# A change to a kernel

A Trainium2 kernel in Tile for eight cores. Each change is traced through the code before it is run; then its result is given, and at the end why.

## The inputs

From the reference program:

~~~python
D_MODEL = 1024
BATCH = 1
SEQ = 1024
DEPTH = 1
SB_HEADS = 8
SB_HEAD_DIM = 128
SB_WIDTH = SB_HEADS * SB_HEAD_DIM
SB_BLOCK = 128
GDN_HEADS = 8
GDN_HEAD_DIM = 128
GDN_WIDTH = GDN_HEADS * GDN_HEAD_DIM
GDN_CONV = 4
GDN_CHUNK = 64
PEER_HEADS = 8
PEER_N_KEYS = 128
PEER_N_EXPERTS = PEER_N_KEYS * PEER_N_KEYS
PEER_D_KEY = 256
PEER_HALF = PEER_D_KEY // 2
PEER_TOPK = 16
PEER_TOKEN_BLOCK = 128
IN_WIDTH = 3 * SB_WIDTH + 3 * GDN_WIDTH + GDN_WIDTH + 2 * GDN_HEADS + 2 * D_MODEL
EPS = 1e-6
kernel_name = "hybrid_stickbreak_gdn_peer_block"
_drawn_inputs = setup_float32
def setup_float32(seed: int = 0) -> dict:
    key = jax.random.key(0)
    ks = jax.random.split(key, 20)
    f32 = jnp.float32
    nrm = lambda k, shape, scale: jax.random.normal(k, shape, f32) * scale
    gain = lambda k, shape: 1.0 + 0.02 * jax.random.normal(k, shape, f32)
    dt = jnp.exp(jax.random.uniform(ks[7], (DEPTH, GDN_HEADS), f32, np.log(1e-3), np.log(1e-1)))
    return {
        "x": jax.random.normal(ks[0], (BATCH, SEQ, D_MODEL), f32),
        "mix_norm_w": gain(ks[1], (DEPTH, D_MODEL)),
        "w_in": nrm(ks[2], (DEPTH, D_MODEL, IN_WIDTH), D_MODEL ** -0.5),
        "sb_q_norm_w": gain(ks[3], (DEPTH, SB_HEAD_DIM)),
        "sb_k_norm_w": gain(ks[4], (DEPTH, SB_HEAD_DIM)),
        "gdn_conv_w": nrm(ks[5], (DEPTH, GDN_CONV, 3 * GDN_WIDTH), GDN_CONV ** -0.5),
        "gdn_a_log": jnp.log(jax.random.uniform(ks[6], (DEPTH, GDN_HEADS), f32, 1.0, 16.0)),
        "gdn_dt_bias": dt + jnp.log(-jnp.expm1(-dt)),
        "gdn_out_norm_w": gain(ks[8], (DEPTH, GDN_HEAD_DIM)),
        "w_branch_sb": nrm(ks[9], (DEPTH, SB_WIDTH, D_MODEL), SB_WIDTH ** -0.5),
        "w_branch_gdn": nrm(ks[10], (DEPTH, GDN_WIDTH, D_MODEL), GDN_WIDTH ** -0.5),
        "w_out": nrm(ks[11], (DEPTH, D_MODEL, D_MODEL), D_MODEL ** -0.5),
        "ffn_norm_w": gain(ks[12], (DEPTH, D_MODEL)),
        "peer_w_q": nrm(ks[13], (DEPTH, D_MODEL, PEER_HEADS * PEER_D_KEY), D_MODEL ** -0.5),
        "peer_keys1": nrm(ks[14], (DEPTH, PEER_HEADS, PEER_N_KEYS, PEER_HALF), PEER_HALF ** -0.5),
        "peer_keys2": nrm(ks[15], (DEPTH, PEER_HEADS, PEER_N_KEYS, PEER_HALF), PEER_HALF ** -0.5),
        "peer_u": nrm(ks[16], (DEPTH, PEER_N_EXPERTS, D_MODEL), D_MODEL ** -0.5),
        "peer_v": nrm(ks[17], (DEPTH, PEER_N_EXPERTS, D_MODEL), PEER_TOPK ** -0.5),
    }
def setup_float32(seed=0):
    import zlib
    import numpy as np
    out = dict(_drawn_inputs(seed))
    spreads = {}
    factors = {'mix_norm_w': 2.896,
     'sb_q_norm_w': 7.777,
     'sb_k_norm_w': 7.49,
     'gdn_out_norm_w': 4.96,
     'ffn_norm_w': 24.874}
    for name, (base, spread) in spreads.items():
        noise = np.random.default_rng([zlib.crc32(name.encode()), seed]).standard_normal(out[name].shape)
        drawn = base * np.exp(spread * noise) if base else spread * noise
        out[name] = __import__('jax').numpy.asarray(drawn.astype(out[name].dtype))
    for name, factor in factors.items():
        out[name] = (out[name] * factor).astype(out[name].dtype)
    return out
def setup_inputs():
    return {k: jnp.asarray(v).astype(jnp.bfloat16) for k, v in setup_float32(0).items()}
~~~

## The kernel

This version passes the check below. Parts that the changes do not touch are left out, as marked.

~~~python
import numpy as np
import ml_dtypes
import concourse.bass as bass
import concourse.tile as tile
from concourse import mybir
from contextlib import ExitStack
F32 = mybir.dt.float32
F32R = mybir.dt.float32r
BF = mybir.dt.bfloat16
I32 = mybir.dt.int32
U32 = mybir.dt.uint32
A = mybir.ActivationFunctionType
ALU = mybir.AluOpType
AX = mybir.AxisListType
ET = mybir.EngineType
S = 1024
D = 1024
P = 128
C = 128
NCH = 8
EPS = 1e-6
GROUPS = [list(range(8))]
HYPER = [(0, 1, 16), (1, 1, 8), (2, 1, 5), (3, 1, 4), (4, 1, 3), (5, 3, 2), (8, 8, 1)]
NCAND = 50
LNEXP = "natural_log_exp_and_others"
def input_shard_spec():
    ax = ("core_a", "core_b", "hbm")
    return {
        "gdn_a_log": (None, ax),
        "gdn_dt_bias": (None, ax),
        "peer_u": (None, ax, None),
        "peer_v": (None, ax, None),
    }
def _consts():
    j = np.arange(P)[:, None]
    i = np.arange(P)[None, :]
    out = [np.eye(P), (j == 0) * np.ones((P, P)), (j == 64) * np.ones((P, P)), (i >= j) * 1.0,
           np.where(j > i, -1.0, 0.0), -np.ones((P, P)), (i > j) * 1.0, np.ones((P, P))]
    for lev in range(7):
        s = 1 << lev
        out.append(((i // (2 * s) == j // (2 * s)) & ((i // s) % 2 == 1) & ((j // s) % 2 == 0)) * 1.0)
    return np.stack(out, 1).astype(ml_dtypes.bfloat16)
class Region:
    def __init__(self, mem, lo, hi):
        self.mem, self.at, self.hi, self.rings = mem, lo * 1024, hi * 1024, {}
    def take(self, shape, dt):
        n = int(np.prod(shape[1:])) * (2 if dt == BF else 4)
        o = self.at
        self.at = (o + n + 31) // 32 * 32
        assert self.at <= self.hi, (self.at, self.hi)
        return o
    def tile(self, shape, dt, name, tag=None, ring=1):
        key = tag or name
        if key not in self.rings:
            self.rings[key] = [[self.take(shape, dt) for _ in range(ring)], 0]
        r = self.rings[key]
        o = r[0][r[1] % len(r[0])]
        r[1] += 1
        return self.mem.tile(shape, dt, name=name, tag=f"{name}_{o}", offset=o)
def kernel(tc, ins, outs, dbg=None):
# ... lines 61 to 63 left out
    def dump(name, ap):
        if dbg is not None and name in dbg:
            nc.gpsimd.dma_start(out=dbg[name][tuple(slice(None) for _ in ap.shape)], in_=ap)
    with ExitStack() as top:
        mem = top.enter_context(tc.sbuf_pool(name="mem", bufs=1))
        ps = top.enter_context(tc.psum_pool(name="ps", bufs=8))
        R = lambda lo, hi: Region(mem, lo, hi)
        def bank(dt=F32, n=512):
            return ps.tile([P, n], dt, name="bk", tag="bk")
        def exchange(dst, src, **kw):
            with tc.collective(replica_groups=GROUPS, shared_outs=[dst], sems=1) as cc:
                (sem,) = cc.sems
                inc = cc.remote_dma_broadcast_einops(dst, src, remote_sem=sem, **kw)
                cc.wait_inc(sem, 16, acquire=[dst])
        H = lambda hf: slice(hf * 512, hf * 512 + 512)
# ... lines 79 to 83 left out
        XR = R(152, 198)
        WSC = R(126, 152)
        cst = nc.inline_tensor(_consts())
        cb = P0.tile([P, 15, P], BF, "cb")
        nc.sync.dma_start(out=cb[:, 0:1, :], in_=cst[:, 0:1, :])
        smr, smr2 = P0.tile([32, P], BF, "smr"), P0.tile([32, P], BF, "smr2")
        rows = lambda name: ins[name][0, :].rearrange("(k p) -> k p", p=P)
        ab16 = P0.tile([P, 8, 16], BF, "ab16")
        ad_r = P0.tile([P, 2], BF, "ad_r")
        xr = [XR.tile([P, D], BF, f"xr{t}") for t in range(8)]
        raws = {}
        order = [4096, 3072, 5120, 0, 1024, 2048, 6144]
        def load_w(off):
            raw = WSC.tile([P, 8, P], BF, "wraw", ring=3)
            nc.sync.dma_start(out=raw[:], in_=ins["w_in"][0, :, bass.ds(pid * P + off, P)].rearrange("(k p) c -> p k c", p=P))
            return raw
# ... lines 100 to 120 left out
        cf = P0.tile([P, 4, P], F32, "cf")
        selr = P0.tile([P, 2, P], F32R, "selr")
        onesr = P0.tile([P, P], F32R, "onesr")
        nonesr = P0.tile([P, P], F32R, "nonesr")
# ... lines 125 to 127 left out
        eps = P0.tile([P, 1], F32, "eps")
        one = P0.tile([P, 1], F32, "one")
        nc.vector.memset(eps[:], EPS)
        nc.vector.memset(one[:], 1.0)
        nega = P0.tile([P, 1], F32, "nega")
        xoT = P0.tile([P, 8, P], BF, "xoT")
        sgT = WD.tile([P, 16, P], F32, "sgT")
        recvo = WD.tile([P, 8, P], BF, "recvo")
        recvg = WD.tile([P, 8, 2, P], BF, "recvg")
        qn = PR.tile([P, S], F32R, "qn")
        kn = PR.tile([P, S], F32R, "kn")
        vn = PR.tile([P, 8, P], BF, "vn")
        gqk = PR.tile([P, NCH, 2, C], F32R, "gqk")
        gv = PR.tile([P, S], F32, "gv")
        zr = PR.tile([P, S], F32, "zr")
        gc = PR.tile([P, S], F32, "gc")
        beta = PR.tile([P, S], F32, "beta")
        nc.scalar.preload_act_table_set(LNEXP)
        XT = R(94, 126)
        xT = XT.tile([P, 8, S], F32R, "xT")
        LG = R(62, 94)
        MS = R(198, 206)
        ssq = P0.tile([P, 8], F32, "ssq")
        rs = P0.tile([P, 8], F32, "rs")
        rsb = MS.tile([P, S], F32, "rsb")
        nc.gpsimd.tensor_copy(cf[:, 0, :], idb)
        sm, sm2 = P0.tile([P, 8], F32, "sm"), P0.tile([P, 24], F32, "sm2")
        mw, cw = sm[:], sm2[:, 0:12].rearrange("p (j i) -> p j i", j=3)
        fw, qw, kw_, gow = sm2[:, 12:20], sm2[:, 20:21], sm2[:, 21:22], sm2[:, 22:23]
        ad = P0.tile([P, 2], F32, "ad")
        ab = P0.tile([P, 8, 2], BF, "ab")
        def load_x(t, on_act):
            b = bank(BF, 1024)
            for k in range(8):
                nc.tensor.transpose(b[:, k * P:(k + 1) * P], xr[t][:, k * P:(k + 1) * P], idb)
            (nc.scalar.copy if on_act else nc.vector.tensor_copy)(xT[:, :, t * P:(t + 1) * P], b[:].rearrange("p (k c) -> p k c", k=8))
        def sq_x(t):
            jk = WSC.tile([P, D], BF, "jk")
            nc.scalar.activation(out=jk[:], in_=xr[t][:], func=A.Square, accum_out=ssq[:, t:t + 1])
        def rs_of(hf):
            s4 = slice(hf * 4, hf * 4 + 4)
            nc.scalar.activation(out=rs[:, s4], in_=ssq[:, s4], func=A.Ln, scale=1.0 / D, bias=eps[:])
            nc.scalar.activation(out=rs[:, s4], in_=rs[:, s4], func=A.Exp, scale=-0.5)
        def rsb_of(hf):
            b = bank()
            for i in range(4):
                nc.tensor.matmul(b[:, i * P:(i + 1) * P], lhsT=rs[:, hf * 4 + i:hf * 4 + i + 1].to_broadcast([P, P]), rhs=idf, start=True, stop=True)
            nc.scalar.copy(rsb[:, H(hf)], b[:])
        def project(w, hf):
            b = bank()
            for k in range(8):
                nc.tensor.matmul(b[:], lhsT=w[:, k, :], rhs=xT[:, k, H(hf)], start=(k == 0), stop=(k == 7))
            return b
        def conv_diag(j):
            dg = GP.tile([P, 4, P], F32R, "dg", ring=2)
            nc.gpsimd.tensor_tensor(out=dg[:], in0=idf.unsqueeze(1).to_broadcast([P, 4, P]), in1=cw[:, j, :].unsqueeze(2).to_broadcast([P, 4, P]), op=ALU.mult)
            return dg
        def scaled_w(off, pieces=1):
            raw = raws.pop(off)
            w = WSC.tile([P, 8, P], F32R, "wsc", ring=3)
            n = 8 // pieces
            for i in range(pieces):
                kk = slice(i * n, i * n + n)
                nc.gpsimd.tensor_tensor(out=w[:, kk], in0=raw[:, kk], in1=mw[:, kk].unsqueeze(2).to_broadcast([P, n, P]), op=ALU.mult)
            i = order.index(off) + 3
            if i < len(order):
                raws[order[i]] = load_w(order[i])
            return w
        GP = R(184, 198)
        HT = R(24, 28)
        ga = XR.tile([P, S], F32, "ga")
        ge = XR.tile([P, S], F32, "ge")
        G = XR.tile([P, S], F32R, "G")
        hTf = WSC.tile([P, 8, P], F32, "hTf")
        hTh = HT.tile([P, 8, P], BF, "hTh")
        ev = lambda dst, hf, b: nc.vector.tensor_tensor(out=dst, in0=b[:], in1=rsb[:, H(hf)], op=ALU.mult)
        def padded():
            gp = GP.tile([P, S + 4], F32R, "gp", ring=2)
            nc.gpsimd.memset(gp[:, 0:4].bitcast(F32), 0.0)
            return gp
        def ev_pad(gp, hf, b):
            ev(gp[:, 4 + hf * 512:4 + hf * 512 + 512], hf, b)
# ... lines 210 to 224 left out
        wab = WSC.tile([P, 8, P], F32R, "wsc", ring=3)
# ... lines 226 to 258 left out
        def conv(j, gp, dg, sl):
            for hf in range(2):
                b = bank()
                for i in range(4):
                    nc.tensor.matmul(b[:], lhsT=dg[:, i, :], rhs=gp[:, 1 + i + hf * 512:1 + i + hf * 512 + 512], start=(i == 0), stop=(i == 3))
                nc.scalar.activation(out=sl[:, H(hf)], in_=b[:], func=A.Silu)
        sl1, sl0 = LG.tile([P, S], F32, "sl1"), LG.tile([P, S], F32, "sl0")
# ... lines 266 to 278 left out
        rst = MS.tile([P, S], BF, "rst")
# ... lines 280 to 291 left out
        qraw, kraw = [LG.tile([P, S], F32, "qraw", ring=2) for _ in range(2)]
        vT = MS.tile([P, S], BF, "vT")
        def sb_ev(raw, w):
            for hf in range(2):
                ev(raw[:, H(hf)], hf, project(w, hf))
# ... lines 297 to 303 left out
        PB = R(152, 198)
        cols = PB.tile([P, 4, 8], F32, "cols")
        gb = PB.tile([16, C], F32, "gb")
# ... lines 307 to 311 left out
        def norm_sq(src, on_pool=False):
            sq = LG.tile([P, S], F32R, "sq", ring=2)
            if on_pool:
                nc.gpsimd.tensor_tensor(out=sq[:], in0=src, in1=src, op=ALU.mult)
            else:
                nc.scalar.activation(out=sq[:], in_=src, func=A.Square)
            return sq
        def norm(sq, src, dst, wcol, scale_in, view=lambda a: a):
            bs = [bank(), bank()]
            for hf in range(2):
                nc.tensor.matmul(bs[hf][:], lhsT=onesr[:], rhs=sq[:, H(hf)], start=True, stop=True)
            norm_tail(bs, src, dst, wcol, scale_in, view)
        def norm_r(bs, scale_in):
            r = LG.tile([P, S], F32, "rr", ring=2)
            for hf in range(2):
                nc.scalar.activation(out=r[:, H(hf)], in_=bs[hf][:], func=A.Ln, scale=scale_in, bias=eps[:])
            nc.scalar.activation(out=r[:], in_=r[:], func=A.Exp, scale=-0.5)
            return r
        def norm_tail(bs, src, dst, wcol, scale_in, view=lambda a: a):
            r = norm_r(bs, scale_in)
            nc.vector.scalar_tensor_tensor(out=dst, in0=view(src), scalar=wcol, in1=view(r[:]), op0=ALU.mult, op1=ALU.mult)
        DT = PB.tile([P, 8, C], F32, "DT")
        egr = PB.tile([P, 8, C], F32, "egr")
        qe = PB.tile([P, 8, C], F32, "qe")
# ... lines 336 to 349 left out
        DTb = PB.tile([P, 8, C], F32, "DTb")
# ... lines 351 to 369 left out
        qws = P0.tile([P, 1], F32, "qws")
        nc.vector.tensor_scalar(out=qws[:], in0=qw, scalar1=P ** -0.5, scalar2=kw_, op0=ALU.mult, op1=ALU.mult)
        att = PB.tile([P, 8, C], F32, "att")
        nlt = PB.tile([P, 8, C], BF, "nlt")
        kbe = PB.tile([P, 8, P], F32, "kbe")
        kwt = PB.tile([P, 8, P], F32, "kwt")
        vb = PB.tile([P, 8, P], F32, "vb")
        pair = {}
        def gdn_pair(c2):
            b = pair[c2] = bank()
            for i in range(2):
                c = c2 * 2 + i
                nc.tensor.matmul(b[:, i * 256:(i + 1) * 256], lhsT=gqk[:, c, 0, :], rhs=gqk[:, c, :, :], start=True, stop=True)
        def gdn_nlt(c2):
            cs = slice(c2 * 2, c2 * 2 + 2)
            bv = pair[c2][:].rearrange("p (c q t) -> p c q t", c=2, q=2)
            nc.vector.scalar_tensor_tensor(out=nlt[:, cs, :], in0=bv[:, :, 0, :], scalar=-1.0, in1=DTb[:, cs, :], op0=ALU.mult, op1=ALU.mult)
        def gdn_att(c2):
            cs = slice(c2 * 2, c2 * 2 + 2)
            bv = pair[c2][:].rearrange("p (c q t) -> p c q t", c=2, q=2)
            nc.vector.tensor_tensor(out=att[:, cs, :], in0=bv[:, :, 1, :], in1=DT[:, cs, :], op=ALU.mult)
        def gdn_nat(c2):
            b = bank()
            for i in range(2):
                c = c2 * 2 + i
                nc.tensor.transpose(b[:, i * 256:i * 256 + P], gqk[:, c, 0, :].bitcast(F32), idf)
                nc.tensor.transpose(b[:, i * 256 + P:(i + 1) * 256], gv[:, c * C:(c + 1) * C], idf)
            for i in range(2):
                c = c2 * 2 + i
                kk, vv = b[:, i * 256:i * 256 + P], b[:, i * 256 + P:(i + 1) * 256]
                nc.vector.tensor_scalar(out=kbe[:, c, :], in0=kk, scalar1=cols[:, 2, c:c + 1], scalar2=None, op0=ALU.mult)
                nc.scalar.mul(out=kwt[:, c, :], in_=kk, mul=DT[:, c, C - 1:C])
                nc.scalar.mul(out=vb[:, c, :], in_=vv, mul=cols[:, 1, c:c + 1])
        PBS, MS2 = R(126, 152), R(198, 206)
        osb = PBS.tile([P, S], BF, "osb")
        geo = lambda c, j: (max(512 * c, P * j), 512 * (c + 1) - max(512 * c, P * j))
        sbs, zs_, obs, as_ = {}, {}, {}, {}
        def z_mm(c, j):
            t0, n = geo(c, j)
            z = zs_[c, j] = bank()
            nc.tensor.matmul(z[:, :n], lhsT=kn[:, j * P:(j + 1) * P], rhs=qn[:, t0:t0 + n], start=True, stop=True)
        def z_clip(c, j):
            t0, n = geo(c, j)
            zc = MS2.tile([P, 512], F32, "zc", ring=2)
            nc.vector.tensor_scalar(out=zc[:, :n], in0=zs_[c, j][:, :n], scalar1=40.0, scalar2=None, op0=ALU.min)
            zs_[c, j] = zc
        def z_logs(c, j):
            t0, n = geo(c, j)
            zc = zs_[c, j]
            e = PBS.tile([P, 512], F32, "sbe", ring=2)
            o = P if t0 == P * j else 0
            sp = PBS.tile([P, 512], BF, "sp1", ring=3) if c else PBS.tile([P, n], BF, f"sp0{j}")
            m = PBS.tile([P, 512], BF, "ms1", ring=3) if c else PBS.tile([P, n], BF, f"ms0{j}")
            nc.scalar.activation(out=e[:, :n], in_=zc[:, :n], func=A.Exp)
            if n > o:
                nc.scalar.activation(out=sp[:, o:n], in_=e[:, o:n], func=A.Ln, bias=one[:])
            nc.scalar.activation(out=e[:, :n], in_=e[:, :n], func=A.Ln, bias=one[:])
            sp, m = sp[:, :n], m[:, :n]
            nc.gpsimd.tensor_tensor(out=m, in0=zc[:, :n], in1=e[:, :n], op=ALU.subtract)
            if o:
                nc.gpsimd.tensor_tensor(out=sp[:, :P], in0=e[:, :P], in1=m_strict, op=ALU.mult)
            sbs[c, j] = (sp, m)
            if j:
                tl = tails[c, j - 1] = PBS.tile([P, 512], F32R, "tl", ring=4)
                if j == 4 * c + 3:
                    nc.gpsimd.tensor_copy(tl[:, :n], sp)
                else:
                    nn = geo(c, j + 1)[1]
                    nc.gpsimd.tensor_tensor(out=tl[:, n - nn:n], in0=sp[:, n - nn:n], in1=tails[c, j][:, :nn], op=ALU.add)
                    if nn < n:
                        nc.gpsimd.tensor_copy(tl[:, :n - nn], sp[:, :n - nn])
        tails = {}
        def p_sum(c, j):
# ... lines 443 to 448 left out
            if j < nj - 1:
                tt, nn = geo(c, j + 1)
                nc.tensor.matmul(pb[:, tt - t0:n], lhsT=nonesr[:], rhs=tails[c, j][:, :nn], start=False, stop=True)
            a = as_[c, j] = MS2.tile([P, 512], BF, "sba", ring=3)
            nc.scalar.activation(out=a[:, :n], in_=pb[:, :n], func=A.Exp)
            if t0 == P * j:
                nc.gpsimd.tensor_tensor(out=a[:, :P], in0=a[:, :P], in1=m_strict, op=ALU.mult)
        def p_out(c, j):
            nj = 4 * c + 4
            if j == nj - 1:
                obs[c] = bank()
            t0, n = geo(c, j)
            nc.tensor.matmul(obs[c][:, t0 - 512 * c:], lhsT=vn[:, j, :], rhs=as_[c, j][:, :n], start=(j == nj - 1), stop=(j == 0), skip_group_check=True)
            if j == 0:
                nc.vector.tensor_copy(osb[:, H(c)], obs[c][:])
        elast = PB.tile([P, 8, 1], F32, "elast")
        tps, ttps, Ts, TTs, nls = {}, {}, {}, {}, {}
        flat = lambda t: t[:].rearrange("p c t -> p (c t)")
        def masked(g, l, eng):
            nls[g, l] = nl = PB.tile([P, 4, C], BF, f"nl{g}", ring=2)
            eng.tensor_tensor(out=nl[:], in0=nlt[:, g * 4:g * 4 + 4, :], in1=lmask(l).unsqueeze(1).to_broadcast([P, 4, C]), op=ALU.mult)
        def solve_init(g):
            masked(g, 0, nc.vector)
            TTs[g] = PB.tile([P, 4, C], BF, f"TT{g}")
            nc.vector.tensor_tensor(out=TTs[g][:], in0=nls[g, 0][:], in1=idb.unsqueeze(1).to_broadcast([P, 4, C]), op=ALU.add)
            tps[g], ttps[g] = bank(), bank()
            for i in range(4):
                nc.tensor.matmul(tps[g][:, i * C:(i + 1) * C], lhsT=TTs[g][:, i, :], rhs=idb, start=(i == 0), stop=True, skip_group_check=True)
            nc.tensor.matmul(ttps[g][:], lhsT=idb, rhs=flat(TTs[g]), start=True, stop=True, skip_group_check=True)
            Ts[g] = PB.tile([P, 4, C], BF, f"T{g}")
            nc.scalar.copy(flat(Ts[g]), tps[g][:])
        WG = R(62, 86)
        wgs = []
        def load_gates():
            n = len(wgs)
            if n < 4:
                wg = WG.tile([P, 8, 512], BF, "wg", ring=3)
                nc.sync.dma_start(out=wg[:], in_=ins["w_in"][0, :, 7184 + n * 512:7184 + (n + 1) * 512].rearrange("(k p) c -> p k c", p=P))
                wgs.append(wg)
        for n in range(3):
            load_gates()
        U = R(94, 126)
        uTs = [U.tile([P, 8, 1024], BF, "uT0")]
        UR, UR2, UR3 = R(110, 126), R(38, 46), R(198, 206)
        urs = []
        def u_load(ring):
            j = len(urs)
            if j < 16:
                ur = (UR if j < 8 else UR2 if j < 12 else UR3).tile([P, D], BF, "ur", ring=ring)
                nc.sync.dma_start(out=ur[:], in_=ins["peer_u"][0, j * P:(j + 1) * P, :])
                urs.append(ur)
        for _ in range(8):
            u_load(8)
        u_done = [0]
        def u_steps(m, eng=None):
            for j in range(u_done[0], u_done[0] + m):
                b = bank(BF, 1024)
                for k in range(8):
                    nc.tensor.transpose(b[:, k * P:(k + 1) * P], urs[j][:, k * P:(k + 1) * P], idb)
                dst, src = uTs[j // 8][:, :, (j % 8) * P:(j % 8 + 1) * P], b[:].rearrange("p (k e) -> p k e", k=8)
                if eng == "both":
                    nc.scalar.copy(dst[:, 0:4], src[:, 0:4])
                    nc.vector.tensor_copy(dst[:, 4:8], src[:, 4:8])
                elif eng == "act" or (eng is None and j % 2):
                    nc.scalar.copy(dst, src)
                else:
                    nc.vector.tensor_copy(dst, src)
            u_done[0] += m
        gate_mm = [(n, i, k) for n in range(4) for i in range(4) for k in range(8)]
        gbk = {}
        def gates(m):
            for _ in range(min(m, len(gate_mm))):
                n, i, k = gate_mm.pop(0)
                if (i, k) == (0, 0):
                    gbk[n] = bank()
                nc.tensor.matmul(gbk[n][:, i * P:(i + 1) * P], lhsT=wgs[n][:, k, i * P:(i + 1) * P], rhs=hTh[:, k, :], start=(k == 0), stop=(k == 7))
                if (i, k) == (3, 7):
                    load_gates()
                    nc.scalar.copy(sgT[:, n * 4:n * 4 + 4, :].rearrange("p a t -> p (a t)"), gbk[n][:])
        bz = project(wz, 0)
        r_q = norm_r(bq, 1.0 / P)
        for c2 in range(4):
# ... lines 531 to 547 left out
        ev(zr[:, H(1)], 1, bz)
        nc.scalar.activation(out=egr[:], in_=ck(gc[:]), func=A.Exp)
        nc.gpsimd.tensor_tensor(out=kn[:], in0=kraw[:], in1=r_k[:], op=ALU.mult)
        nc.gpsimd.tensor_tensor(out=qe[:], in0=gqk[:, :, 1, :].bitcast(F32), in1=egr[:], op=ALU.mult)
        zl = [(c, j) for c in range(2) for j in reversed(range(4 * c + 4))]
        sums, outs_ = list(zl), list(zl)
        def do_sum():
            if sums:
                p_sum(*sums.pop(0))
        def do_out():
            if len(outs_) > len(sums) + (1 if sums else 0):
                p_out(*outs_.pop(0))
        for l in range(1, 7):
            Aa = {}
            for g in range(2):
# ... lines 563 to 565 left out
                Aa[g] = PB.tile([P, 4, C], BF, f"Aa{g}")
                nc.vector.tensor_copy(flat(Aa[g]), ap_[:])
            if l < 6:
                for g in range(2):
                    masked(g, l + 1, nc.vector)
            gates(8 if l > 1 else 0)
            for g in range(2):
                for i in range(4):
                    nc.tensor.matmul(ttps[g][:, i * C:(i + 1) * C], lhsT=Aa[g][:, i, :], rhs=TTs[g][:, i, :], start=False, stop=True, skip_group_check=True)
                if l < 6:
                    for i in range(4):
                        nc.tensor.matmul(tps[g][:, i * C:(i + 1) * C], lhsT=TTs[g][:, i, :], rhs=Aa[g][:, i, :], start=False, stop=True, skip_group_check=True)
                    Ts[g] = PB.tile([P, 4, C], BF, f"T{g}")
                    nc.scalar.copy(flat(Ts[g]), tps[g][:])
                    TTs[g] = PB.tile([P, 4, C], BF, f"TT{g}")
                    (nc.scalar.copy if g else nc.vector.tensor_copy)(flat(TTs[g]), ttps[g][:])
            if l < 5:
                gdn_nat(l - 1)
            else:
                for k in zl[2 * l - 10:2 * l - 8]:
                    z_mm(*k)
                    z_clip(*k)
                    z_logs(*k)
            gates(8 if l > 1 else 0)
            if l == 1:
                nc.vector.tensor_copy(elast[:], egr[:, :, C - 1:C])
# ... lines 592 to 598 left out
        WBR = R(62, 94)
        wb = []
        def load_branches():
            for nm in ("w_branch_sb", "w_branch_gdn"):
                wb.append(WBR.tile([P, 8, D], BF, nm))
                wload(nc.sync, wb[-1][:], nm)
        wload = lambda eng, dst, name: eng.dma_start(out=dst, in_=ins[name][0].rearrange("(k p) c -> p k c", p=P))
        zs1 = [k for k in zl if k[0]]
        def do_z():
            if zs1:
                k = zs1.pop(0)
                z_mm(*k)
                z_clip(*k)
                z_logs(*k)
        for _ in range(4):
            u_load(4)
        TTf = PB.tile([P, 8, C], F32, "TTf", tag="DTb")
        nkc = PB.tile([P, 8, C], F32, "nkc", tag="egr")
        for g in range(2):
            cs = slice(g * 4, g * 4 + 4)
            nc.vector.tensor_copy(TTf[:, cs, :].rearrange("p c t -> p (c t)"), ttps[g][:])
        do_z()
        do_sum()
        for g in range(2):
            cs = slice(g * 4, g * 4 + 4)
            b = bank()
            for i in range(4):
# ... lines 626 to 628 left out
        oT = PB.tile([P, S], F32, "oT", tag="DT")
        sq = PR.tile([P, S], F32R, "sqo", tag="gc")
        r = PR.tile([P, S], F32, "ro", tag="beta")
        og = PB.tile([P, 2, S], BF, "og", tag="kbe")
        su = PR.tile([P, S], F32, "su", tag="gv")
        def z_silu(hf):
            nc.vector.tensor_scalar(out=su[:, H(hf)], in0=zr[:, H(hf)], scalar1=-1.0, scalar2=40.0, op0=ALU.mult, op1=ALU.min)
            nc.scalar.activation(out=su[:, H(hf)], in_=su[:, H(hf)], func=A.Exp)
            nc.scalar.activation(out=su[:, H(hf)], in_=su[:, H(hf)], func=A.Ln, bias=one[:])
        def gdn_sq(h):
            nc.scalar.activation(out=sq[:, h], in_=oT[:, h], func=A.Square)
        def gdn_var(h):
            n = h.stop - h.start
            b = bank()
            nc.tensor.matmul(b[:, :n], lhsT=onesr[:], rhs=sq[:, h], start=True, stop=True)
            nc.scalar.activation(out=r[:, h], in_=b[:, :n], func=A.Ln, scale=1.0 / P, bias=eps[:])
        def gdn_scale(h):
            nc.vector.scalar_tensor_tensor(out=r[:, h], in0=r[:, h], scalar=-0.5, in1=su[:, h], op0=ALU.mult, op1=ALU.subtract)
            nc.scalar.activation(out=r[:, h], in_=r[:, h], func=A.Exp)
        def gdn_out2(h):
            nc.vector.tensor_tensor(out=r[:, h], in0=r[:, h], in1=zr[:, h], op=ALU.mult)
            nc.vector.scalar_tensor_tensor(out=oT[:, h], in0=oT[:, h], scalar=gow, in1=r[:, h], op0=ALU.mult, op1=ALU.mult)
            nc.scalar.copy(og[:, 0, h], oT[:, h])
            nc.vector.tensor_tensor(out=og[:, 1, h], in0=oT[:, h], in1=og[:, 0, h], op=ALU.subtract)
        st = None
        s1, s2, s3 = slice(0, 512), slice(512, 896), slice(896, 1024)
        for c in range(8):
            vbk = bank()
            nc.tensor.matmul(vbk[:, :P], lhsT=TTf[:, c, :], rhs=vb[:, c, :], start=True, stop=(c == 0))
            do_out()
            if c:
                nc.tensor.matmul(vbk[:, :P], lhsT=nkc[:, c, :], rhs=st[:], start=False, stop=True)
            gates(6)
            vnew = PB.tile([P, P], F32, "vnew", ring=2)
            nc.vector.tensor_copy(vnew[:], vbk[:, :P])
            ob = bank()
            if c:
                nc.tensor.matmul(ob[:, :C], lhsT=st[:], rhs=qe[:, c, :], start=True, stop=False)
            do_sum()
            if c < 7:
                sb_ = bank()
                nc.tensor.matmul(sb_[:, :P], lhsT=kwt[:, c, :], rhs=vnew[:], start=True, stop=True)
                st2 = MS2.tile([P, P], F32, "st2", ring=2)
                if c:
                    nc.vector.scalar_tensor_tensor(out=st2[:], in0=st[:], scalar=elast[:, c, :], in1=sb_[:, :P], op0=ALU.mult, op1=ALU.add)
                else:
                    nc.vector.tensor_copy(st2[:], sb_[:, :P])
            nc.tensor.matmul(ob[:, :C], lhsT=vnew[:], rhs=att[:, c, :], start=(c == 0), stop=True)
            nc.scalar.copy(oT[:, c * C:(c + 1) * C], ob[:, :C])
            do_z()
            gates(6)
            if c in (1, 2, 7):
                do_sum()
            do_out()
            if c == 3:
                gates(128)
                load_branches()
            if c == 4:
                gdn_sq(s1)
            if c == 5:
                gdn_var(s1)
            if c == 6:
                gdn_scale(s1)
                gdn_sq(s2)
            if c == 7:
                gdn_sq(s3)
                gdn_var(s2)
                gdn_out2(s1)
            if c in (1, 2):
                z_silu(c - 1)
            u_steps(1, "dve")
            if c == 7:
                uTs.append(U.tile([P, 8, 1024], BF, "uT1"))
            if c < 7:
                st = st2
        do_out()
        do_sum()
        gdn_var(s3)
        gdn_scale(s2)
        u_steps(1, "act")
        while sums or outs_:
            do_sum()
            do_out()
        gdn_scale(s3)
        gdn_out2(s2)
        gdn_out2(s3)
        dump("osb", osb[:])
        dump("oT", oT[:])
        region_b.__exit__(None, None, None)
        nc.scalar.activation(out=sgT[:], in_=sgT[:], func=A.Sigmoid)
        nc.scalar.preload_act_table_set(LNEXP)
        exchange(recvo[:], osb[:], rearrange="R p (S t) -> S p R t")
        exchange(recvg[:], og[:], rearrange="R p a (S t) -> S p R a t")
        WOR = R(126, 146)
        wo = WOR.tile([P, 8, D], BF, "wo")
        for _ in range(4):
            u_load(4)
        wload(nc.sync, wo[:], "w_out")
        keysT = WOR.tile([P, 8, 2, P], BF, "keysT")
        KR = R(146, 150)
        krs = []
        for nm in ("peer_keys1", "peer_keys2"):
            kr = KR.tile([P, 8, P], BF, "kr", ring=2)
            nc.sync.dma_start(out=kr[:], in_=ins[nm][0].rearrange("h n d -> n h d"))
            krs.append(kr)
        WQ = R(152, 184)
        wqs = [WQ.tile([P, 8, 512], BF, f"wq{q4}") for q4 in range(4)]
        for q4 in range(2):
            nc.sync.dma_start(out=wqs[q4][:], in_=ins["peer_w_q"][0][:, q4 * 512:(q4 + 1) * 512].rearrange("(k p) c -> p k c", p=P))
        HA = R(28, 44)
        hall = HA.tile([P, 2, 8, 8, 64], BF, "hall")
        PD1, PD2 = R(46, 62), R(184, 198)
        mT = PD1.tile([P, 8, P], F32, "mT")
        mh = PD1.tile([P, 8, P], BF, "mh")
        ml = PD1.tile([P, 8, P], BF, "ml")
        x2T = R(22, 26).tile([P, 8, P], F32, "x2T")
        u_steps(1)
        for src, w, parts in ((0, wb[0], 1), (1, wb[1], 2)):
            if src:
                u_steps(3)
                for q4 in range(2, 4):
                    nc.sync.dma_start(out=wqs[q4][:], in_=ins["peer_w_q"][0][:, q4 * 512:(q4 + 1) * 512].rearrange("(k p) c -> p k c", p=P))
            for g in range(2):
                b = bank()
                for i in range(4):
                    n = g * 4 + i
                    for k in range(8):
                        for a in range(parts):
                            rhs = recvo[:, k, :] if src == 0 else recvg[:, k, a, :]
                            nc.tensor.matmul(b[:, i * P:(i + 1) * P], lhsT=w[:, k, n * P:(n + 1) * P], rhs=rhs, start=(k == 0 and a == 0), stop=(k == 7 and a == parts - 1))
                ks = slice(g * 4, g * 4 + 4)
                bv = b[:].rearrange("p (k t) -> p k t", k=4)
                if src == 0:
                    nc.vector.tensor_tensor(out=mT[:, ks, :], in0=bv, in1=sgT[:, ks, :], op=ALU.mult)
                else:
                    t_ = PD1.tile([P, 4, P], F32, "mt", tag=f"mt{g}")
                    nc.vector.tensor_tensor(out=t_[:], in0=bv, in1=sgT[:, 8 + g * 4:12 + g * 4, :], op=ALU.mult)
                    nc.vector.tensor_tensor(out=mT[:, ks, :], in0=mT[:, ks, :], in1=t_[:], op=ALU.add)
                    nc.scalar.copy(mh[:, ks, :], mT[:, ks, :])
                    nc.vector.tensor_tensor(out=ml[:, ks, :], in0=mT[:, ks, :], in1=mh[:, ks, :], op=ALU.subtract)
        dump("mT", mT[:])
        u_steps(1)
        sq2 = PD2.tile([P, 8, P], BF, "sq2")
        for g in range(2):
            b = bank()
            for i in range(4):
                n = g * 4 + i
                for k in range(8):
                    nc.tensor.matmul(b[:, i * P:(i + 1) * P], lhsT=wo[:, k, n * P:(n + 1) * P], rhs=mh[:, k, :], start=(k == 0), stop=False)
                    nc.tensor.matmul(b[:, i * P:(i + 1) * P], lhsT=wo[:, k, n * P:(n + 1) * P], rhs=ml[:, k, :], start=False, stop=(k == 7))
            ks = slice(g * 4, g * 4 + 4)
            nc.vector.tensor_tensor(out=x2T[:, ks, :], in0=b[:].rearrange("p (k t) -> p k t", k=4), in1=xoT[:, ks, :], op=ALU.add)
            nc.scalar.activation(out=sq2[:, ks, :], in_=x2T[:, ks, :], func=A.Square)
        dump("x2T", x2T[:])
        b = bank()
        for k in range(8):
            nc.tensor.matmul(b[:, :P], lhsT=onesb, rhs=sq2[:, k, :], start=(k == 0), stop=(k == 7))
        rs2 = PD2.tile([P, P], F32, "rs2")
        nc.scalar.activation(out=rs2[:], in_=b[:, :P], func=A.Ln, scale=1.0 / D, bias=eps[:])
        nc.scalar.activation(out=rs2[:], in_=rs2[:], func=A.Exp, scale=-0.5)
        x2w = PD1.tile([P, 8, P], F32, "x2w", tag="mT")
        hh = PD1.tile([P, 2, 8, 64], BF, "hh")
        nc.vector.tensor_tensor(out=x2w[:], in0=x2T[:], in1=fw.unsqueeze(2).to_broadcast([P, 8, P]), op=ALU.mult)
        for sd in range(2):
            b3 = bank(BF, 1024)
            for h in range(8):
                nc.tensor.transpose(b3[:, h * P:(h + 1) * P], krs[sd][:, h, :], idb)
            nc.scalar.copy(keysT[:, :, sd, :], b3[:].rearrange("p (h n) -> p h n", h=8))
        u_steps(1, "act")
        tk = lambda ap, f: ap[:, :, f * 64:(f + 1) * 64]
        rsf = lambda f: rs2[:, f * 64:(f + 1) * 64].unsqueeze(1).to_broadcast([P, 8, 64])
# ... lines 800 to 802 left out
        SC = R(14, 22).tile([P, 16, P], F32, "SC")
        qq = []
        def score(g):
            b2 = bank()
            for i in range(4):
                row = g * 4 + i
                for a in range(2):
                    nc.tensor.matmul(b2[:, i * P:(i + 1) * P], lhsT=qq[g][a][:, i * P:(i + 1) * P], rhs=keysT[:, row // 2, row % 2, :], start=(a == 0), stop=(a == 1))
            nc.scalar.copy(SC[:, g * 4:g * 4 + 4, :].rearrange("p a n -> p (a n)"), b2[:])
        for g in range(4):
            b = bank()
# ... lines 814 to 816 left out
            qh = PD2.tile([P, 512], BF, "qh", ring=2)
            ql = PD2.tile([P, 512], BF, "ql", ring=2)
            nc.scalar.copy(qh[:], b[:])
            nc.vector.tensor_tensor(out=ql[:], in0=b[:], in1=qh[:], op=ALU.subtract)
            qq.append((qh, ql))
            if g:
                score(g - 1)
        u_steps(1, "act")
        score(3)
        dump("SC", SC[:])
        GAR = R(62, 94)
        GA = GAR.tile([P, 16, 2, 8, 64], BF, "GA")
        def act_tile(f, j):
            b = bank()
            for k in range(8):
                nc.tensor.matmul(b[:], lhsT=uTs[j // 8][:, k, (j % 8) * P:(j % 8 + 1) * P], rhs=hall[:, f, :, k, :], start=(k == 0), stop=(k == 7))
            nc.scalar.activation(out=GA[:, j, f].rearrange("p r t -> p (r t)"), in_=b[:], func=A.Gelu)
        acts = [(f, j) for f in range(2) for j in range(16)]
        NA1, NA2 = 14, 24
        for f, j in acts[:NA1]:
            act_tile(f, j)
        TK = R(126, 142)
        v16 = TK.tile([P, 16, 16], F32, "v16")
        i16 = TK.tile([P, 16, 16], U32, "i16")
        for row in range(16):
            s2 = TK.tile([P, P], F32, "s2", ring=2)
            nc.vector.max(out=v16[:, row, 0:8], in_=SC[:, row, :])
            nc.vector.max_index(out=i16[:, row, 0:8], in_max=v16[:, row, 0:8], in_values=SC[:, row, :])
            nc.vector.match_replace(out=s2[:], in_to_replace=v16[:, row, 0:8], in_values=SC[:, row, :], imm_value=-3e38)
            nc.vector.max(out=v16[:, row, 8:16], in_=s2[:])
            nc.vector.max_index(out=i16[:, row, 8:16], in_max=v16[:, row, 8:16], in_values=s2[:])
        idx = TK.tile([P, 8, 2, 16], F32, "idx")
        nc.vector.tensor_copy(idx[:].rearrange("p h s i -> p (h s) i"), i16[:])
        nc.vector.tensor_scalar(out=idx[:, :, 0, :], in0=idx[:, :, 0, :], scalar1=128.0, scalar2=None, op0=ALU.mult)
        vv = v16[:].rearrange("p (h s) i -> p h s i", s=2)
        cand = TK.tile([P, 8, NCAND], F32, "cand")
        pay = TK.tile([P, 8, NCAND], F32, "pay")
# ... lines 854 to 860 left out
        topv = TK.tile([P, 8, 16], F32, "topv")
        for h in range(8):
            c2 = TK.tile([P, NCAND], F32, "c2", ring=2)
# ... lines 864 to 867 left out
        sel = TK.tile([P, 8, NCAND], F32, "sel")
        nc.vector.tensor_tensor(out=sel[:], in0=cand[:], in1=bc(topv[:, :, 15:16]), op=ALU.is_ge)
        gt = TK.tile([P, 8, NCAND], F32, "gt")
# ... lines 871 to 873 left out
        zs = TK.tile([P, 8], F32, "zs")
# ... lines 875 to 877 left out
        gi = TK.tile([P, 8, NCAND], I32, "gi")
        nc.vector.tensor_scalar(out=gi[:], in0=gt[:], scalar1=float(2 ** 20 - 1), scalar2=None, op0=ALU.mult)
        g1 = TK.tile([P, 8, NCAND], I32, "g1")
        g0 = TK.tile([P, 8, NCAND], I32, "g0")
        nc.vector.tensor_scalar(out=g1[:], in0=gi[:], scalar1=10, scalar2=None, op0=ALU.logical_shift_right)
        nc.vector.tensor_scalar(out=g0[:], in0=gi[:], scalar1=1023, scalar2=None, op0=ALU.bitwise_and)
        SG = R(14, 22)
        ex = SG.tile([P, 2, 8, 16], F32, "ex")
        for f, g_ in ((0, g1), (1, g0)):
            key = TK.tile([P, 8, NCAND], F32, "key", tag=("gt", "gi")[f])
            nc.vector.scalar_tensor_tensor(out=key[:], in0=pay[:], scalar=1024.0, in1=g_[:], op0=ALU.mult, op1=ALU.add)
            nc.vector.scalar_tensor_tensor(out=key[:], in0=key[:], scalar=1.0, in1=sel[:], op0=ALU.add, op1=ALU.mult)
            for h in range(8):
                c2 = TK.tile([P, NCAND], F32, "c2", ring=2)
# ... lines 892 to 894 left out
        exi = SG.tile([P, 2, P], I32, "exi")
        nc.vector.tensor_scalar(out=exi[:], in0=ex[:].rearrange("p f h k -> p f (h k)"), scalar1=-1.0, scalar2=None, op0=ALU.add)
        ti = SG.tile([P, 4, P], I32, "ti")
# ... lines 898 to 900 left out
        tf = SG.tile([P, 3, P], F32, "tf")
# ... lines 902 to 907 left out
        eT = SG.tile([P, 3, P], BF, "eT")
# ... lines 909 to 914 left out
        for j in range(16):
            vj = (V1 if j < 9 else V2).tile([P, D], BF, f"v{j}")
            nc.sync.dma_start(out=vj[:], in_=ins["peer_v"][0, j * P:(j + 1) * P, :])
            vt.append(vj)
        IO = R(146, 150)
        iot = IO.tile([P, P, 16], BF, "iot")
        nc.gpsimd.iota(iot[:], pattern=[[1, P], [0, 16]], base=0, channel_multiplier=0, allow_small_or_imprecise_dtypes=True)
        OHR = R(126, 142)
        WSR = R(198, 206)
        WRR = R(152, 184)
        wr = [WRR.tile([P, 8, 16, 32], BF, f"wr{q}") for q in range(4)]
        FR, PRR, FO = R(94, 104), R(36, 46), R(28, 36)
        FIN = (R(110, 126), R(126, 142))
        rest = list(acts[NA2:])
        def onehots(u):
            tq = slice(u * 16, u * 16 + 16)
            oh = [OHR.tile([P, P, 16], BF, f"oh{e}", ring=2) for e in range(2)]
            for e in range(2):
                nc.vector.tensor_tensor(out=oh[e][:], in0=iot[:], in1=eT[:, e, tq].unsqueeze(1).to_broadcast([P, P, 16]), op=ALU.is_equal)
            nc.vector.tensor_tensor(out=oh[0][:], in0=oh[0][:], in1=eT[:, 2, tq].unsqueeze(1).to_broadcast([P, P, 16]), op=ALU.mult)
            return oh
        def scatter(u, oh, ws):
            for t4 in range(4):
                b = bank()
                for i in range(4):
                    t = t4 * 4 + i
                    nc.tensor.matmul(b[:, i * P:(i + 1) * P], lhsT=oh[1][:, :, t], rhs=oh[0][:, :, t], start=True, stop=True)
                o = (u % 2) * 16 + t4 * 4
                nc.scalar.copy(ws[:, :, o:o + 4], b[:].rearrange("p (t e) -> p e t", t=4))
        def weigh(q):
            f, t0 = q // 2, (q % 2) * 32
            for j in range(16):
                g_ = GA[:, j, f, :, t0:t0 + 32]
                nc.vector.tensor_tensor(out=g_, in0=g_, in1=wr[q][:, :, j, :], op=ALU.mult)
        def scatter_half(u, ws, fill):
            oh = onehots(u)
            fill()
            scatter(u, oh, ws)
            if u % 2:
                q = u // 2
                exchange(wr[q][:], ws[:], rearrange="R p (S j) t -> S p R j t")
        def partial(part, d2, q, k0):
            f, t0 = q // 2, (q % 2) * 32
            b = bank()
            for dd in range(2):
                d = d2 * 2 + dd
                for j in range(16):
                    nc.tensor.matmul(b[:, dd * 256:(dd + 1) * 256], lhsT=vt[j][:, d * P:(d + 1) * P], rhs=GA[:, j, f, :, t0:t0 + 32], start=(j == 0), stop=(j == 15))
            nc.scalar.copy(part[:, d2 * 2 - k0:d2 * 2 + 2 - k0, :].rearrange("p a t -> p (a t)"), b[:])
        def send(part, nk):
            prec = PRR.tile([P, 8, nk, 32], BF, "prec", ring=2)
            exchange(prec[:], part[:], rearrange="R p k (S t) -> S p R k t")
            return prec
        def finish(prec, q, k0, nk):
# ... lines 969 to 972 left out
            fo = FO.tile([P, nk, 32], BF, "fo", ring=2)
# ... lines 974 to 977 left out
            ft = FO.tile([32, nk * P], BF, "ft", ring=2)
# ... lines 979 to 981 left out
            fin = FIN[(q + k0 // 4) % 2].tile([32, 8, nk * P], BF, "fin")
            exchange(fin[:], ft[:], repeat="R p d -> S p R d")
            nc.sync.dma_start(out=out[0].rearrange("(r q i) d -> q i r d", q=4, i=32)[q][:, :, k0 * P:(k0 + nk) * P], in_=fin[:])
        def some_acts():
            for _ in range(2):
                act_tile(*rest.pop(0))
        for q in range(2):
            ws = WSR.tile([P, P, 32], BF, "ws")
# ... lines 990 to 994 left out
        for q in range(3):
            part = FR.tile([P, 8, 256], BF, "part", ring=2)
            if q < 2:
                ws = WSR.tile([P, P, 32], BF, "ws")
# ... lines 999 to 1007 left out
        half = [FR.tile([P, 4, 256], BF, "part", ring=2) for _ in range(2)]
# ... lines 1009 to 1017 left out
~~~

## The check

Each version is built for the chip and then run in the instruction-level simulator with its race detector on. The run must end, and the outputs must be finite and agree with the reference within bounds. A version can fail by a data race, a semaphore race, a deadlock, NaN or inf, wrong values, a read of memory that it has not written, or a refusal by the build. The simulator fills memory that was never written with NaN and refuses most reads of bytes that still belong to an earlier tile. Tile gives a tile its slot at its first write; tiles of one tag take their slots in the order in which the code first writes them, while other ready work may be reordered; a deadlock over slots is found when the kernel is built.

## Change 1, to the kernel above

~~~diff
--- before.py
+++ after.py
@@ -516,6 +516,10 @@
             u_done[0] += m
         gate_mm = [(n, i, k) for n in range(4) for i in range(4) for k in range(8)]
         gbk = {}
+        def gate_sigmoid(n):
+            g_ = sgT[:, n * 4:n * 4 + 4, :]
+            nc.vector.tensor_scalar(out=g_, in0=g_, scalar1=1e30, scalar2=1.0, op0=ALU.min, op1=ALU.add)
+            nc.vector.reciprocal(g_, g_)
         def gates(m):
             for _ in range(min(m, len(gate_mm))):
                 n, i, k = gate_mm.pop(0)
@@ -524,7 +528,7 @@
                 nc.tensor.matmul(gbk[n][:, i * P:(i + 1) * P], lhsT=wgs[n][:, k, i * P:(i + 1) * P], rhs=hTh[:, k, :], start=(k == 0), stop=(k == 7))
                 if (i, k) == (3, 7):
                     load_gates()
-                    nc.scalar.copy(sgT[:, n * 4:n * 4 + 4, :].rearrange("p a t -> p (a t)"), gbk[n][:])
+                    nc.scalar.activation(out=sgT[:, n * 4:n * 4 + 4, :].rearrange("p a t -> p (a t)"), in_=gbk[n][:], func=A.Exp, scale=-1.0)
         bz = project(wz, 0)
         r_q = norm_r(bq, 1.0 / P)
         for c2 in range(4):
@@ -612,6 +616,10 @@
                 z_logs(*k)
         for _ in range(4):
             u_load(4)
+        WOA, WOR = R(188, 196), R(126, 146)
+        wo_ = [WOA.tile([P, 4, D], BF, "woa")]
+        w_o = ins["w_out"][0].rearrange("(k p) c -> p k c", p=P)
+        nc.sync.dma_start(out=wo_[0][:], in_=w_o[:, 0:4])
         TTf = PB.tile([P, 8, C], F32, "TTf", tag="DTb")
         nkc = PB.tile([P, 8, C], F32, "nkc", tag="egr")
         for g in range(2):
@@ -619,6 +627,7 @@
             nc.vector.tensor_copy(TTf[:, cs, :].rearrange("p c t -> p (c t)"), ttps[g][:])
         do_z()
         do_sum()
+        do_z()
         for g in range(2):
             cs = slice(g * 4, g * 4 + 4)
             b = bank()
@@ -651,16 +660,20 @@
             nc.scalar.copy(og[:, 0, h], oT[:, h])
             nc.vector.tensor_tensor(out=og[:, 1, h], in0=oT[:, h], in1=og[:, 0, h], op=ALU.subtract)
         st = None
-        s1, s2, s3 = slice(0, 512), slice(512, 896), slice(896, 1024)
+        s1, s2, s3 = slice(0, 512), slice(512, 768), slice(768, 1024)
         for c in range(8):
             vbk = bank()
             nc.tensor.matmul(vbk[:, :P], lhsT=TTf[:, c, :], rhs=vb[:, c, :], start=True, stop=(c == 0))
             do_out()
             if c:
                 nc.tensor.matmul(vbk[:, :P], lhsT=nkc[:, c, :], rhs=st[:], start=False, stop=True)
+            if c == 7:
+                gdn_var(s2)
             gates(6)
             vnew = PB.tile([P, P], F32, "vnew", ring=2)
             nc.vector.tensor_copy(vnew[:], vbk[:, :P])
+            if c == 7:
+                gdn_scale(s2)
             ob = bank()
             if c:
                 nc.tensor.matmul(ob[:, :C], lhsT=st[:], rhs=qe[:, c, :], start=True, stop=False)
@@ -675,14 +688,19 @@
                     nc.vector.tensor_copy(st2[:], sb_[:, :P])
             nc.tensor.matmul(ob[:, :C], lhsT=vnew[:], rhs=att[:, c, :], start=(c == 0), stop=True)
             nc.scalar.copy(oT[:, c * C:(c + 1) * C], ob[:, :C])
-            do_z()
-            gates(6)
-            if c in (1, 2, 7):
-                do_sum()
-            do_out()
+            if c < 7:
+                if c in (0, 1, 6):
+                    do_sum()
+                do_z()
+                gates(6)
+                do_out()
             if c == 3:
                 gates(128)
                 load_branches()
+            if c in (1, 2):
+                z_silu(c - 1)
+            if 2 < c < 7:
+                gate_sigmoid(c - 3)
             if c == 4:
                 gdn_sq(s1)
             if c == 5:
@@ -690,40 +708,32 @@
             if c == 6:
                 gdn_scale(s1)
                 gdn_sq(s2)
-            if c == 7:
-                gdn_sq(s3)
-                gdn_var(s2)
-                gdn_out2(s1)
-            if c in (1, 2):
-                z_silu(c - 1)
-            u_steps(1, "dve")
-            if c == 7:
-                uTs.append(U.tile([P, 8, 1024], BF, "uT1"))
             if c < 7:
+                u_steps(1, "dve")
                 st = st2
+        gdn_sq(s3)
         do_out()
-        do_sum()
         gdn_var(s3)
-        gdn_scale(s2)
+        gdn_out2(s1)
+        do_out()
+        gdn_out2(s2)
+        do_out()
+        assert not sums and not outs_
+        gdn_scale(s3)
+        gdn_out2(s3)
         u_steps(1, "act")
-        while sums or outs_:
-            do_sum()
-            do_out()
-        gdn_scale(s3)
-        gdn_out2(s2)
-        gdn_out2(s3)
+        uTs.append(U.tile([P, 8, 1024], BF, "uT1"))
         dump("osb", osb[:])
         dump("oT", oT[:])
         region_b.__exit__(None, None, None)
-        nc.scalar.activation(out=sgT[:], in_=sgT[:], func=A.Sigmoid)
-        nc.scalar.preload_act_table_set(LNEXP)
         exchange(recvo[:], osb[:], rearrange="R p (S t) -> S p R t")
         exchange(recvg[:], og[:], rearrange="R p a (S t) -> S p R a t")
-        WOR = R(126, 146)
-        wo = WOR.tile([P, 8, D], BF, "wo")
         for _ in range(4):
             u_load(4)
-        wload(nc.sync, wo[:], "w_out")
+        wo_.append(WOR.tile([P, 4, D], BF, "wob"))
+        gate_dma = WOR.tile([1, 16], BF, "gate_dma")
+        nc.sync.dma_start(out=gate_dma[:], in_=recvg[0:1, 0, 0, 0:16])
+        nc.sync.dma_start(out=wo_[1][:], in_=w_o[:, 4:8])
         keysT = WOR.tile([P, 8, 2, P], BF, "keysT")
         KR = R(146, 150)
         krs = []
@@ -742,7 +752,7 @@
         mh = PD1.tile([P, 8, P], BF, "mh")
         ml = PD1.tile([P, 8, P], BF, "ml")
         x2T = R(22, 26).tile([P, 8, P], F32, "x2T")
-        u_steps(1)
+        u_steps(2)
         for src, w, parts in ((0, wb[0], 1), (1, wb[1], 2)):
             if src:
                 u_steps(3)
@@ -774,8 +784,8 @@
             for i in range(4):
                 n = g * 4 + i
                 for k in range(8):
-                    nc.tensor.matmul(b[:, i * P:(i + 1) * P], lhsT=wo[:, k, n * P:(n + 1) * P], rhs=mh[:, k, :], start=(k == 0), stop=False)
-                    nc.tensor.matmul(b[:, i * P:(i + 1) * P], lhsT=wo[:, k, n * P:(n + 1) * P], rhs=ml[:, k, :], start=False, stop=(k == 7))
+                    nc.tensor.matmul(b[:, i * P:(i + 1) * P], lhsT=wo_[k // 4][:, k % 4, n * P:(n + 1) * P], rhs=mh[:, k, :], start=(k == 0), stop=False)
+                    nc.tensor.matmul(b[:, i * P:(i + 1) * P], lhsT=wo_[k // 4][:, k % 4, n * P:(n + 1) * P], rhs=ml[:, k, :], start=False, stop=(k == 7))
             ks = slice(g * 4, g * 4 + 4)
             nc.vector.tensor_tensor(out=x2T[:, ks, :], in0=b[:].rearrange("p (k t) -> p k t", k=4), in1=xoT[:, ks, :], op=ALU.add)
             nc.scalar.activation(out=sq2[:, ks, :], in_=x2T[:, ks, :], func=A.Square)
~~~

### Trace

1. The hunks, in order.
 - `gate_sigmoid(n)` is new: DVE min/add and `reciprocal` in place on `sgT[:, 4n:4n+4, :]`.
 - The gate evacuation becomes ACT `Exp` with `scale=-1.0`, from bank `gbk[n]` into `sgT`.
 - `woa` is a new 8 KiB tile at 188–196 KiB, loaded on the sync queue before the GDN scan.
 - A second `do_z()` stands before the scan. It touches `zc`, `sbe`, `sp1`, `ms1`, `tl` and a bank.
 - `s2`/`s3` become 512–768 and 768–1024. `gdn_var(s2)` and `gdn_scale(s2)` move into c = 7.
 - The order of `do_sum`, `do_z` and `do_out` changes, with extra sums at c = 0, 1, 6.
 - `gate_sigmoid(c - 3)` runs at c = 3..6. `u_steps` runs only for c < 7, and `uT1` is appended later.
 - The tail has three `do_out` calls and an assert. `Sigmoid` and a table preload go.
 - `wob` (8 KiB), `gate_dma` (32 B) and `keysT` now fill `WOR`. `u_steps(2)` replaces `u_steps(1)`, and the w_out matmuls index `wo_[k // 4][:, k % 4, ...]`.

2. Gates. Is each quarter of `sgT` complete before `gate_sigmoid` reads it? At c = 3 `gate_mm` is empty before `gate_sigmoid(0)` is reached, and n = 1, 2, 3 follow at c = 4, 5, 6. Each quarter is converted once. The value is 1/(1+exp(-x)); a finite exp above 1e30 becomes 1e30 and its reciprocal 1e-30. Both DVE ops use fp32 SBUF with identical input and output, and the ACT op reads PSUM and writes SBUF. The later products with `sgT` therefore see a sigmoid, as before.

3. Table preload. Does removing it leave Ln or Exp with a wrong table? The ScalarE page of the Trainium skill says a compiler pass puts a load before every activation that needs one, and that the `natural_log_exp_and_others` set holds both functions. The removed preload followed the removed Sigmoid. Nothing is lost.

4. Space for `woa`, in bytes from the start of `PB` (152 KiB), for the printed tiles:
 - `cols` 128 and `gb` 512 end at 640. `DT`, `egr`, `qe`, `DTb`, `att` at 4096 each end at 21120; `nlt` at 23168; `kbe`, `kwt`, `vb` at 35456; `elast` at 35488.
 - `nl0` (two slots) ends at 37536, `TT0` 38560, `T0` 39584, `nl1` 41632, `TT1` 42656, `T1` 43680, `Aa0` 44704, `Aa1` 45728, `vnew` (two slots) 46752. The limit is 47104, so unprinted `PB` tiles can add at most 352.
 - `woa` covers 36864 to 45056. It meets only part of `nl0`, the `TT`/`T`/`nl1` tiles, `Aa0` and part of `Aa1`. Even shifted by 352, `vb` ends at 35808 and `vnew` starts no lower than 45728.

5. Are the covered solve tiles dead? The last printed reads are the l = 6 matmuls `lhsT=Aa[g][:, i, :], rhs=TTs[g][:, i, :]`, and `TTf` is copied from `ttps`, which is PSUM. The DMA comes after that loop in code, and Tile makes it wait for those accessors. Lines 626 to 628 are not printed and are not guessed at. Later, `PD2` tiles at 184–198 KiB can meet `woa`: `sq2` ends at 186 KiB and `qh`, `ql` are written only after the w_out matmuls in code. This overlap is ordered.

6. Attention counts. `zl` has 12 entries, four of c = 0 and eight of c = 1. Z1–z4 are issued at l = 5 and 6. By the printed lines, z5, sum 1 and z6 precede the scan. Then:
 - c = 0: sums 2, 3, z7, out 1. c = 1: out 2, sums 4, 5, z8, out 3. c = 2: out 4, sum 6, z9, out 5.
 - c = 3: sum 7, z10, out 6. c = 4: sum 8, z11, out 7. c = 5: sum 9, z12, out 8.
 - c = 6: sums 10, 11, out 9. c = 7: out 10, sum 12. Tail: outs 11 and 12, and the third call finds nothing.
 The assert holds, and `osb` is complete before its exchange.

7. Rings under that order. `sp1`/`ms1` (3 slots): z8 reuses z5's slot after sum 5, z9 after sum 6, z12 after sum 9; each sum stands earlier in code. `sba` (3 slots): sum 4 needs out 1, sum 5 out 2, sum 11 out 8, sum 12 out 9; all stand earlier. These close on code order alone.

8. `tl` (4 slots) is tighter. Z1, z2, z3, z5 take slots 0..3 and z6 takes slot 0 again. Slot 0 held `tails[0, 2]`, which sum 2 reads: `rhs=tails[c, j][:, :nn]` with (c, j) = (0, 2). Z6 is now traced before the scan, while sum 2 comes at c = 0. In the earlier order z6 followed sum 2. Is this a stale read or a deadlock?

9. A stale read is excluded: z6's tile is a new tile with the same tag and offset, and a release depends on all accessors of the old tile, including sum 2's matmul traced later. So z6's Pool write into `tl` must wait for sum 2. A cycle needs sum 2 to depend on that write. Its operands in the printed lines are `tails[0, 2]`, `nonesr`, a bank, the `sba` tile and `m_strict`. `tails[1, 5]` is read only by z7 and sum 7, both later.

10. Could the bank pool close the cycle, since banks are first written in code order? Between z6 and sum 2 come z6's bank, freed by `z_clip`; the two banks of the `nkc` block, whose lines are partly left out; `vbk`, freed by the `vnew` copy; and possibly a gate bank, freed by ACT. None of the printed users reads z6's `tl`. On Pool, the matmul that frees slot 0 needs no work behind the waiting write. From z7 on, t6 reuses t2 after sum 3 and t7 reuses t3 after sum 4, both in code order. The hidden part of `p_sum` is an unchecked dependence here.

11. GDN tail. `gdn_sq(s2)` at c = 6 reads oT columns 512–767, written at c = 4, 5. `gdn_var(s2)` at c = 7 uses its own bank; both `vbk` matmuls stand before it in code. `gdn_sq(s3)` follows the c = 7 copy of oT, and each `gdn_out2` follows its `gdn_scale`. The three slices cover 0–1023.

12. U tiles. Seven loop steps plus one ACT step do j = 0..7 into `uT0`. Then 2 + 3 + 1 + 1 + 1 finish j = 8..15, with `uT1` appended before j = 8. It overlays `UR`, whose eight tiles are all read by then. The total is 16.

13. `WOR`: `wob` 126–134 KiB, then 32 B, then `keysT` 4 KiB, within 20 KiB. `wob` covers `osb`, so its DMA waits for the first exchange. `gate_dma` reads `recvg[0:1, 0, 0, 0:16]` as a [1, 16] source after the second exchange has acquired it; nobody reads the copy. The exchanges precede it in code and need nothing queued behind it, so no cross-core cycle appears. `TK` now overlays `keysT`, and its writes follow `score(3)` in code. Matmul halves map k = 0..3 to `woa` and 4..7 to `wob`, matching the two DMAs.

14. Weighing. No certain fault appears. The riskiest access is z6's first write into the `tl` slot still owed to sum 2; it closes because the release waits for `rhs=tails[c, j][:, :nn]` and that matmul needs nothing from z6. A slot deadlock there is the main remaining way to fail. The forecast is a pass, with moderate confidence.

Verdict before the run: it passes the check (chance of passing: 64 in 100).

### Result

The version passed the check.

## Why change 1 passed

A near version deadlocked:

~~~text
concourse.bass_interp.DeadlockException: Deadlock detected!
Tile vnew_1238 (needed by I-1239, InstTensorCopy from kernel.py::674) is waiting for a slot of tag 'vnew_201376' of pool 'mem' (bufs=1); live tiles on the bytes of that tag's free slots: woa_1173.
Tile w_branch_sb_1473 (needed by I-1474, InstDMACopy from kernel.py::609) is waiting for a slot of tag 'w_branch_sb_63488' of pool 'mem' (bufs=1); live tiles on the bytes of that tag's free slots: wg_929.
If tiles on the same bytes must be live at the same time, give one of them other bytes, for example with offset= or a larger ring window.
[cut]
~~~

From that version to this one:

~~~diff
--- before.py
+++ after.py
@@ -617,5 +617,5 @@
         for _ in range(4):
             u_load(4)
-        WOA, WOR = R(190, 198), R(126, 146)
+        WOA, WOR = R(188, 196), R(126, 146)
         wo_ = [WOA.tile([P, 4, D], BF, "woa")]
         w_o = ins["w_out"][0].rearrange("(k p) c -> p k c", p=P)
@@ -753,5 +753,5 @@
         ml = PD1.tile([P, 8, P], BF, "ml")
         x2T = R(22, 26).tile([P, 8, P], F32, "x2T")
-        u_steps(1)
+        u_steps(2)
         for src, w, parts in ((0, wb[0], 1), (1, wb[1], 2)):
             if src:
~~~

The narrowest place is the new `woa` tile, which lies on bytes of the `PB` region. It is written before the scan and read only by the w_out matmuls, `lhsT=wo_[k // 4][:, k % 4, ...]`, so no tile first written in between that those matmuls depend on may share its bytes.

`WOA, WOR = R(188, 196), R(126, 146)` keeps that true. `woa` takes bytes 192512 to 200704. The tag `vnew_201376` puts the first `vnew` slot at 201376, 672 bytes above, and the second ends at 202400. Below `woa`, `elast` ends at 191136. What `woa` covers is solve scratch: part of `nl0`, then `TT0`, `T0`, `nl1`, `TT1`, `T1`, `Aa0` and part of `Aa1`. No printed line after the scan begins uses these.

With `R(190, 198)` the tile took 194560 to 202752 and covered both `vnew` slots. The message names `vnew_1238` waiting on `woa_1173`. `woa` is released only after the w_out matmuls, which need `mh`, hence the exchanged `og`, `oT` and `vnew`: a cycle. The `w_branch_sb_1473` wait on `wg_929` is likely a consequence, since the gate matmuls reading `wg` stand among the stuck scan. The deciding rule, that live bytes give no slot, comes from the message; the addresses come from the code. The other line that differs, `u_steps(2)`, is no part of this fault: with `u_steps(1)` the printed steps add up to 15 of 16 blocks, which would leave part of `uT1` unwritten, and the message does not speak of it.

On a chip. No chip run of this version is shown, and a pass in the simulator leaves that open.

The trace in hindsight. The forecast was right. Step 4 decided it: its offsets recount correctly, and `vnew` at 45728 in `PB` is exactly 201376, so no unprinted tile shifted it, while `woa` ends at 45056. Step 1 is false in "`gdn_var(s2)` and `gdn_scale(s2)` move into c = 7": `gdn_var(s2)` already ran at c = 7 and only moved earlier there; `gdn_scale(s2)` came in from the tail. Nothing rested on it.

Step 14 ranked the `tl` slot as riskiest, though the near version broke on `woa`. The pass settles for the build the doubts of steps 9 and 10 over z6 waiting for sum 2, which rested partly on hidden `p_sum` lines, and step 5's doubt over lines 626 to 628.

To carry over. When a long-lived tile is prefetched into bytes of an older region, add up the region in bytes and check every tile first written between the prefetch and its last reader, small ring tiles at the region's end included.
